# A change to a kernel

A Trainium2 kernel in Tile. Each change is traced through the code before it is run; then its result is given, and at the end why.

## The inputs

From the reference program:

~~~python
D_MODEL = 1024
BATCH = 1
SEQ = 1024
DEPTH = 1
DEC_BATCH = 1
DEC_SEQ = 256
PAST_LEN = 128
GRID_W = 64
GDN_HEADS = 4
GDN_DK = 128
GDN_DV = 128
CONV_K = 5
CHUNK = 64
ATT_HEADS = 4
ATT_KV_HEADS = 2
ATT_HD = 128
ATT_GROUP = ATT_HEADS // ATT_KV_HEADS
Q_BLOCK = 128
ROPE_THETA = 10000.0
D_FF = 4 * D_MODEL
EPS = 1e-6
GDN_QK = GDN_HEADS * GDN_DK
GDN_VW = GDN_HEADS * GDN_DV
GDN_CONV_W = 2 * GDN_QK + GDN_VW
ATT_Q = ATT_HEADS * ATT_HD
ATT_KV = ATT_KV_HEADS * ATT_HD
MIX_WIDTH = GDN_VW + ATT_Q
IN_SIZES = (GDN_CONV_W, GDN_VW, GDN_HEADS, GDN_HEADS, GDN_HEADS, GDN_HEADS, ATT_Q, ATT_KV, ATT_KV)
IN_WIDTH = sum(IN_SIZES)
kernel_name = "hybrid_bidir_gdn_axial_gqa_encoder"
_drawn_inputs = setup_inputs
def setup_inputs(seed: int = 0) -> dict:
    key = jax.random.key(seed)
    ks = jax.random.split(key, 20)
    f32 = jnp.float32
    def gain(k, shape):
        return 1.0 + 0.1 * jax.random.normal(k, shape, f32)
    dt = jnp.exp(jax.random.uniform(ks[6], (DEPTH, 2, GDN_HEADS), f32, math.log(0.001), math.log(0.1)))
    dt_bias = dt + jnp.log(-jnp.expm1(-dt))
    A_log = jnp.log(jax.random.uniform(ks[7], (DEPTH, 2, GDN_HEADS), f32, 1.0, 16.0))
    return {
        "x_prompt": jax.random.normal(ks[0], (BATCH, SEQ, D_MODEL), f32),
        "x_sample": jax.random.normal(ks[1], (DEC_BATCH, DEC_SEQ, D_MODEL), f32),
        "norm_mix_pre": gain(ks[2], (DEPTH, D_MODEL)),
        "w_in": jax.random.normal(ks[3], (DEPTH, D_MODEL, IN_WIDTH), f32) * D_MODEL ** -0.5,
        "conv_w": jax.random.normal(ks[4], (DEPTH, CONV_K, GDN_CONV_W), f32) * CONV_K ** -0.5,
        "A_log_f": A_log[:, 0],
        "A_log_b": A_log[:, 1],
        "dt_bias_f": dt_bias[:, 0],
        "dt_bias_b": dt_bias[:, 1],
        "gdn_norm_w": gain(ks[8], (DEPTH, GDN_DV)),
        "q_norm_w": gain(ks[9], (DEPTH, ATT_HD)),
        "k_norm_w": gain(ks[10], (DEPTH, ATT_HD)),
        "w_out": jax.random.normal(ks[11], (DEPTH, MIX_WIDTH, D_MODEL), f32) * MIX_WIDTH ** -0.5,
        "norm_mix_post": gain(ks[12], (DEPTH, D_MODEL)),
        "norm_mlp_pre": gain(ks[13], (DEPTH, D_MODEL)),
        "w_up": jax.random.normal(ks[14], (DEPTH, D_MODEL, D_FF), f32) * D_MODEL ** -0.5,
        "w_down": jax.random.normal(ks[15], (DEPTH, D_FF, D_MODEL), f32) * D_FF ** -0.5,
        "norm_mlp_post": gain(ks[16], (DEPTH, D_MODEL)),
    }
def setup_inputs(seed=0):
    import zlib
    import numpy as np
    out = dict(_drawn_inputs(seed))
    spreads = {}
    factors = {'q_norm_w': 3.855, 'k_norm_w': 3.766}
    for name, (base, spread) in spreads.items():
        noise = np.random.default_rng([zlib.crc32(name.encode()), seed]).standard_normal(out[name].shape)
        drawn = base * np.exp(spread * noise) if base else spread * noise
        out[name] = __import__('jax').numpy.asarray(drawn.astype(out[name].dtype))
    for name, factor in factors.items():
        out[name] = (out[name] * factor).astype(out[name].dtype)
    return out
~~~

## The kernel

This version passes the check below. Parts that the changes do not touch are left out, as marked.

~~~python
import math
from contextlib import ExitStack
import numpy as np
import concourse.bass as bass
import concourse.tile as tile
from concourse import mybir
F32 = mybir.dt.float32
F32R = mybir.dt.float32r
BF16 = mybir.dt.bfloat16
I32 = mybir.dt.int32
AF = mybir.ActivationFunctionType
ALU = mybir.AluOpType
AX = mybir.AxisListType
PSUM = bass.MemoryType.PSUM
DRAM = bass.MemoryType.DRAM
DM = 1024
NT = 10
TOK = 1280
NPR = 8
H = 4
KD = 8
FF = 4096
EPS = 1e-6
MAGIC = float(0x5F3759DF)
SEQS = ((0, 8), (8, 2))
Q = 2
LA = 15
VP = 2
NPB = 2
WI = 11
UT = 8
ORDER = (
    "K0 K0 K0 K0 E0 E0 E0 E0 K1 E0 K1 S0 K1 K1 L0 E1 E1 V0 V0 E1 E1 L0 E1 K2 K2 K2 K2 E2 E2 E2 V1 E2 E2 "
    "V1 S1 K3 S2 K3 K3 L1 L1 V2 K3 L2 V2 V3 V3 E3 L2 a0 a0 E3 E3 a4 E3 E3 a4 S3 L3 a5 L3 a5 a6 a6 a1 a1 "
    "a2 a2 a3 a3 a7 a7"
)
def consts():
    idx = np.arange(128)
    ident = np.eye(128, dtype=np.float32)
    lt = (idx[:, None] < idx[None, :]).astype(np.float32)
    le = (idx[:, None] <= idx[None, :]).astype(np.float32)
    cst = np.concatenate([ident, lt, lt.T, le, le.T], axis=1)
    t = np.arange(1024)
    inv = 10000.0 ** (-np.arange(32, dtype=np.float64) / 32)
    row = inv[:, None] * (t // 64)[None, :]
    col = inv[:, None] * (t % 64)[None, :]
    cos = np.concatenate([np.cos(row)] * 2 + [np.cos(col)] * 2)
    sin = np.concatenate([-np.sin(row), np.sin(row), -np.sin(col), np.sin(col)])
    rope = np.stack([cos, sin], axis=1).astype(np.float32)
    return np.ascontiguousarray(cst), np.ascontiguousarray(rope)
def build(ctx, tc, I, O):
    nc = tc.nc
    V, S, G, T, SP = nc.vector, nc.scalar, nc.gpsimd, nc.tensor, nc.sync
    def pool(name, bufs=1, side=None, space=None):
        kw = {}
        if side:
            kw["side"] = side
        if space is not None:
            kw["space"] = space
        return tc.tile_pool(name=name, bufs=bufs, **kw)
    def f32(ap):
        return ap.bitcast(F32)
    def split(hi, lo, src, heng=None, leng=None):
        (S.copy if heng is None else heng)(hi, src)
        (V if leng is None else leng).tensor_tensor(lo, src, f32(hi), ALU.subtract)
    def rsqrt(p, out, ss, n, inv_n, tag, x_out=None):
        x = x_out if x_out is not None else p.tile([128, n], F32, tag=f"{tag}x", name=f"{tag}x")
        xh = p.tile([128, n], F32, tag=f"{tag}h", name=f"{tag}h")
        y = p.tile([128, n], F32, tag=f"{tag}y", name=f"{tag}y")
        t = p.tile([128, n], F32, tag=f"{tag}t", name=f"{tag}t")
# ... lines 71 to 74 left out
        for i in range(3):
            if n == 1:
                V.scalar_tensor_tensor(t, y, xh, y, ALU.mult, ALU.mult)
            else:
                V.tensor_tensor(t, y, y, ALU.mult)
                V.tensor_tensor(t, t, xh, ALU.mult)
            V.scalar_tensor_tensor(out if i == 2 else y, t, 1.5, y, ALU.add, ALU.mult)
    const = ctx.enter_context(pool("const"))
    gcs = ExitStack()
    gc = gcs.enter_context(pool("gc", side="right"))
    ps = ctx.enter_context(pool("ps", space=PSUM))
    pst = ExitStack()
    ps2 = [pst.enter_context(pool("ps2", space=PSUM))]
    dr = ctx.enter_context(pool("dr", space=DRAM))
    eps = const.tile([128, 1], F32, name="eps")
    G.memset(eps, EPS)
    z_d = dr.tile([TOK, 512], F32, name="z_d")
    aqkv_d = [dr.tile([128, TOK], F32, name=f"aqkv{j}_d") for j in range(6)]
    arot_d = [dr.tile([128, TOK], F32, name=f"arot{j}_d") for j in range(8)]
    scale = 128.0 ** -0.5
    og_d = dr.tile([TOK, 512], F32, name="og_d")
    vis_d = [dr.tile([128, NT, 9, 128], F32, name=f"vis{h}_d") for h in range(H)]
    oT_d = dr.tile([128, NT, 4, 128], F32, name="oT_d")
    x1_d = dr.tile([TOK, DM], F32, name="x1_d")
    def mm_tile(name="mm"):
        return ps.tile([128, 512], F32, tag="mm", name=name, bufs=3)
    def b_tile(tag, bufs, own=None):
        def get(name=None):
            return (own or ps2[0]).tile([128, 512], F32, tag=tag, name=name or tag, bufs=bufs)
        return get
    tr_tile = b_tile("tr", 2, ps)
    tq_tile = b_tile("tq", 1)
    iv_tile = b_tile("iv", 1)
    at_tile = b_tile("at", 1)
    ch_tile = b_tile("ch", 2)
    po_tile = b_tile("po", 1)
    pd_tile = b_tile("pd", 3)
    def x_rows(t):
        return I["x_prompt"][t * 128:(t + 1) * 128] if t < NPR else I["x_sample"][(t - NPR) * 128:(t - NPR + 1) * 128]
    def y_rows(t):
        return O["y_prompt"][t * 128:(t + 1) * 128] if t < NPR else O["y_sample"][(t - NPR) * 128:(t - NPR + 1) * 128]
    tstack = ExitStack()
    tp_ = tstack.enter_context(pool("tp"))
    hstack = ExitStack()
    hp = hstack.enter_context(pool("hp"))
    h_hi = hp.tile([128, KD, TOK], F32R, name="h_hi")
    h_lo = hp.tile([128, KD, TOK], F32R, name="h_lo")
    gates = gc.tile([128, NT, 16], F32, name="gates")
# ... lines 123 to 126 left out
    def x_load(t):
        x = xs.tile([128, DM], F32, tag="x", name="x", bufs=3)
        SP.dma_start(out=x, in_=x_rows(t))
        return x
    x = x_load(0)
    ident = const.tile([128, 128], F32, name="ident")
    SP.dma_start(out=ident, in_=I["c_cst"][:, 0:128])
    wpre = xs.tile([128, DM], F32, name="wpre")
    SP.dma_start(out=wpre, in_=I["norm_mix_pre"].partition_broadcast(128))
    def to_T(p, xn, d_hi, d_lo, t):
        for g in range(2):
            tp = tr_tile("xt")
            for k in range(4):
                T.transpose(tp[:, k * 128:(k + 1) * 128], xn[:, (g * 4 + k) * 128:(g * 4 + k + 1) * 128], ident)
            src = tp.rearrange("p (k c) -> p k c", k=4)
            hi = d_hi[:, g * 4:g * 4 + 4, t * 128:(t + 1) * 128]
            lo = d_lo[:, g * 4:g * 4 + 4, t * 128:(t + 1) * 128]
            split(hi, lo, src)
    def x_proc(t, x):
        junk = xs.tile([128, DM], F32, tag="junk", name="junk", bufs=1)
        ss = xs.tile([128, 1], F32, tag="ss", name="ss", bufs=3)
        S.activation(junk, x, AF.Square, accum_out=ss)
        rs = xs.tile([128, 1], F32, tag="rs", name="rs", bufs=3)
        rsqrt(xs, rs, ss, 1, 1.0 / DM, "n0")
        xn = xs.tile([128, DM], F32, tag="xn", name="xn", bufs=2)
        V.scalar_tensor_tensor(xn, x, rs, wpre, ALU.mult, ALU.mult)
        to_T(xs, xn, h_hi, h_lo, t)
    w_in = I["w_in"]
    def load_block(segs):
        wts = []
        for k in range(KD):
            raw = xp.tile([128, 512], F32, tag="wraw", name="wraw", bufs=4)
# ... lines 159 to 162 left out
            whi = xp.tile([128, 512], F32R, tag="whi", name="whi", bufs=8)
            wlo = xp.tile([128, 512], F32R, tag="wlo", name="wlo", bufs=8)
# ... lines 165 to 167 left out
    def nat_mm(t, wts):
        tk = slice(t * 128, (t + 1) * 128)
        pm = mm_tile("pn")
        for k in range(KD):
            whi, wlo = wts[k]
            T.matmul(pm, lhsT=h_hi[:, k, tk], rhs=whi, start=(k == 0), stop=False)
            T.matmul(pm, lhsT=h_hi[:, k, tk], rhs=wlo, start=False, stop=False)
            T.matmul(pm, lhsT=h_lo[:, k, tk], rhs=whi, start=False, stop=(k == KD - 1))
        return pm
    def nat_z(t, wts):
        tk = slice(t * 128, (t + 1) * 128)
        pm = nat_mm(t, wts)
        th = xp.tile([128, 512], F32, tag="th", name="th", bufs=2)
        S.activation(th, pm, AF.Tanh, scale=0.5)
        zs = xp.tile([128, 4, 128], F32, tag="zs", name="zs", bufs=2)
        V.scalar_tensor_tensor(zs.rearrange("p a b -> p (a b)"), th, 1.0, pm, ALU.add, ALU.mult)
        G.tensor_tensor(zs, zs, gw[:, None, :].to_broadcast([128, 4, 128]), ALU.mult)
        SP.dma_start(out=z_d[tk], in_=zs.rearrange("p a b -> p (a b)"))
    x_proc(0, x)
    wz = load_block([(1536, 512)])
    gw = gc.tile([128, 128], F32, name="gw")
    SP.dma_start(out=gw, in_=I["gdn_norm_w"].partition_broadcast(128))
# ... lines 190 to 194 left out
    incl = gc.tile([128, 2, 128], F32, name="incl")
    SP.dma_start(out=incl, in_=I["c_cst"][:, 384:640].rearrange("p (a b) -> p a b", a=2))
    m_le, m_ge = incl[:, 0], incl[:, 1]
    strict = gc.tile([128, 2, 128], F32R, name="strict")
    G.dma_start(out=strict, in_=I["c_cst"][:, 128:384].rearrange("p (a b) -> p a b", a=2))
    r_lt, r_gt = strict[:, 0], strict[:, 1]
    m_lt, m_gt = f32(r_lt), f32(r_gt)
    identr = gc.tile([128, 128], F32R, name="identr")
    V.tensor_copy(identr, ident)
    nmask = gc.tile([128, 2, 128], F32R, name="nmask")
    V.tensor_scalar(nmask, f32(strict), -1e30, None, ALU.mult)
    ones1 = gc.tile([128, 1], F32, name="ones1")
    G.memset(ones1, 1.0)
    ssa = gc.tile([128, 6, NT], F32, name="ssa")
    rsa = const.tile([128, 6, NT], F32, name="rsa")
    nsa = const.tile([128, 4, NT], F32, name="nsa")
    nw = gc.tile([128, 2, 2], F32, name="nw")
    rows = xp.tile([60, 128], F32, name="rows")
    SP.dma_start(out=rows, in_=I["conv_w"].rearrange("k (c p) -> (k c) p", p=128))
    nrow = xp.tile([2, 2, 128], F32, name="nrow")
    for i, nm in enumerate(("q_norm_w", "k_norm_w")):
        SP.dma_start(out=nrow[i:i + 1, 0], in_=I[nm][None, :])
# ... lines 217 to 224 left out
    cw = gc.tile([128, 5, 12], F32, name="cw")
    V.tensor_scalar(cw.rearrange("p k c -> p (k c)"), pw[:, 0:60], 0.5, None, ALU.mult)
    gw_raw = xp.tile([128, KD, 16], F32, name="gw_raw")
    SP.dma_start(out=gw_raw, in_=w_in[:, 2048:2064].rearrange("(k p) c -> p k c", p=128))
    gw2 = xp.tile([128, KD, 32], F32R, name="gw2")
    split(gw2[:, :, 0:16], gw2[:, :, 16:32], gw_raw)
    for t0, n in ((0, 512), (512, 512), (1024, 256)):
# ... lines 232 to 236 left out
        gT = xp.tile([32, 512], F32, tag="gT", name="gT", bufs=2)
# ... lines 238 to 242 left out
        pv = pt[:, :m * 32].rearrange("p (j c) -> p j c", j=m)
        tmp = xp.tile([128, 4, 16], F32, tag="gtmp", name="gtmp", bufs=2)
# ... lines 245 to 251 left out
    ab = gt.tile([128, 2, 8], F32, name="ab")
    for i, nm in enumerate(("A_log_f", "A_log_b", "dt_bias_f", "dt_bias_b")):
        SP.dma_start(out=ab[:, i // 2, (i % 2) * 4:(i % 2) * 4 + 4], in_=I[nm].partition_broadcast(128))
    na = gt.tile([128, 8], F32, name="na")
    S.activation(na, ab[:, 0], AF.Exp)
    V.tensor_scalar(na, na, -1.0, None, ALU.mult)
    NG = NT * 8
    beta = gc.tile([128, NT, 8], F32, name="beta")
    gg = gt.tile([128, NT, 8], F32, name="gg")
    gtmp = gt.tile([128, 4, NT, 8], F32, name="gtmp2")
# ... lines 262 to 281 left out
    gr = gc.tile([128, 2, NT, 8], F32R, name="gr")
    split(gr[:, 0], gr[:, 1], gg)
    ones = gt.tile([128, 128], F32, name="ones")
    G.memset(ones, 1.0)
    cum = gc.tile([128, 3, NT, 8], F32, name="cum")
    pc = tr_tile("pc")[:, 0:240].rearrange("p (a t c) -> p a t c", a=3, t=NT)
    for d in range(2):
        gd = gg[:, :, 4 * d:4 * d + 4]
# ... lines 290 to 292 left out
    negc = gc.tile([128, NT, 8], F32, name="negc")
    V.tensor_scalar(negc, cum[:, 0], -1.0, None, ALU.mult)
    gts.close()
    gp = gst.enter_context(pool("gp", side="right"))
    rqa = gc.tile([128, H, NT], F32, name="rqa")
    sca = gc.tile([128, H, NT, 2], F32, name="sca")
    X64 = gp.tile([128, NT, 64], F32, name="X64")
    G.memset(X64, 0.0)
    def col(t):
        return slice(t * 128 + (2 if t >= NPR else 0), t * 128 + (2 if t >= NPR else 0) + 128)
    def proj_T(c, dst, segs):
        wts = []
        for g in range(2):
            raw = tp_.tile([128, 4, 128], F32, tag="wraw", name="wraw", bufs=2)
            SP.dma_start(out=raw, in_=w_in[g * 512:(g + 1) * 512, c:c + 128].rearrange("(k p) c -> p k c", p=128))
            whi = tp_.tile([128, 4, 128], F32R, tag="whi", name="whi", bufs=3)
            wlo = tp_.tile([128, 4, 128], F32R, tag="wlo", name="wlo", bufs=3)
            split(whi, wlo, raw)
            wts.append((whi, wlo))
        for t0, n, c0 in segs:
            pm = mm_tile("pt")
            for k in range(KD):
                whi, wlo = (w[:, k % 4] for w in wts[k // 4])
                T.matmul(pm[:, :n], lhsT=whi, rhs=h_hi[:, k, t0:t0 + n], start=(k == 0), stop=False)
                T.matmul(pm[:, :n], lhsT=whi, rhs=h_lo[:, k, t0:t0 + n], start=False, stop=False)
                T.matmul(pm[:, :n], lhsT=wlo, rhs=h_hi[:, k, t0:t0 + n], start=False, stop=(k == KD - 1))
            S.copy(dst[:, c0:c0 + n], pm[:, :n])
    def sum_sq(p, tp, n, ss):
        for j in range(n):
            junk = p.tile([128, 128], BF16, tag="gj", name="gj", bufs=1)
            S.activation(junk, tp[:, j * 128:(j + 1) * 128], AF.Square, accum_out=ss[:, j:j + 1])
    att = {}
    def att_proj(j):
        if not att:
            rope = gp.tile([128, 2, 1282], F32, tag="qk", name="rope", bufs=2)[:, :, 0:1024]
            SP.dma_start(out=rope, in_=I["c_rope"])
            att[0] = rope
        rope = att[0]
        c = (2064 + j * 128, 2576 + (j - 4) * 128, 2832 + (j - 6) * 128)[max(0, j - 2) // 2]
        raw = tp_.tile([128, TOK], F32, tag="cp", name="araw", bufs=2)
        proj_T(c, raw, ((0, 512, 0), (512, 512, 512), (1024, 256, 1024)))
        if j < 6:
            SP.dma_start(out=aqkv_d[j], in_=raw)
            xw = tp_.tile([128, TOK], F32, tag="cy", name="axw", bufs=1)
            for b in range(4):
                SP.dma_start(out=xw[b * 32:b * 32 + 32], in_=aqkv_d[j][(b ^ 1) * 32:(b ^ 1) * 32 + 32])
        yield
        for t0 in range(0, NT, 4):
            n = min(4, NT - t0)
            tp = at_tile("at")
            for i in range(n):
                T.transpose(tp[:, i * 128:(i + 1) * 128], raw[:, (t0 + i) * 128:(t0 + i + 1) * 128], ident)
            if j < 6:
                sum_sq(gp, tp, n, ssa[:, j, t0:t0 + n])
            else:
                cs = slice(t0 * 128, (t0 + n) * 128)
                vn = gp.tile([128, 512], F32, tag="kn", name="avn", bufs=3)[:, :n * 128]
                S.copy(vn, tp[:, :n * 128])
                SP.dma_start(out=arot_d[j][:, cs], in_=vn)
        if j >= 6:
            return
        rs = rsa[:, j]
        rsqrt(gp, rs, ssa[:, j], NT, 1.0 / 128, "na")
        w = nw[:, j // 4]
        for c0, n in ((0, 1024), (1024, 256)):
            cs = slice(c0, c0 + n)
            V.scalar_tensor_tensor(raw[:, cs], raw[:, cs], w[:, 0:1], rope[:, 0, :n], ALU.mult, ALU.mult)
            V.scalar_tensor_tensor(xw[:, cs], xw[:, cs], w[:, 1:2], rope[:, 1, :n], ALU.mult, ALU.mult)
        G.tensor_tensor(raw, raw, xw, ALU.add)
        if j >= 4:
            for t0 in range(0, NT, 4):
                n = min(4, NT - t0)
                pr = at_tile("prk")
                for i in range(n):
                    T.matmul(pr[:, i * 128:(i + 1) * 128], lhsT=rs[:, t0 + i:t0 + i + 1].to_broadcast([128, 128]), rhs=ident,
                             start=True, stop=True)
                cs = slice(t0 * 128, (t0 + n) * 128)
                V.tensor_tensor(raw[:, cs], raw[:, cs], pr[:, :n * 128], ALU.mult)
        else:
            V.tensor_scalar(rs, rs, scale, None, ALU.mult)
            V.tensor_scalar(nsa[:, j], rs, -1.0, None, ALU.mult)
        SP.dma_start(out=arot_d[j], in_=raw)
    def conv_proj(ct, dst):
        cp = tp_.tile([128, 1286], F32, tag="cp", name="cp", bufs=2)
        for c0 in (0, 1026, 1284):
            G.memset(cp[:, c0:c0 + 2], 0.0)
        proj_T(ct * 128, cp, ((0, 512, 2), (512, 512, 514), (1024, 256, 1028)))
        yield
        y = tp_.tile([128, 1282], F32, tag="cy", name="cy", bufs=1)
        S.activation(y, cp[:, 0:1282], AF.Copy, scale=cw[:, 0, ct:ct + 1])
        S.activation(dst, cp[:, 4:1286], AF.Copy, scale=cw[:, 4, ct:ct + 1])
        for i in range(1, 4):
            V.scalar_tensor_tensor(y, cp[:, i:i + 1282], cw[:, i, ct:ct + 1], y, ALU.mult, ALU.add)
        G.tensor_tensor(y, y, dst, ALU.add)
        S.activation(dst, y, AF.Tanh)
        V.scalar_tensor_tensor(dst, dst, 1.0, y, ALU.add, ALU.mult)
    qks, irks, Cs, Rms = {}, {}, {}, {}
    def gdn_qk(h):
        qk = gp.tile([128, 2, 1282], F32, tag="qk", name="qk", bufs=2)
        qks[h] = qk
        yield from conv_proj(4 + h, qk[:, 1])
        ssq = gp.tile([128, 2, NT], F32, tag="ssq", name="ssq", bufs=2)
        for t0 in range(0, NT, 4):
            n = min(4, NT - t0)
            tp = tq_tile("kt")
            for j in range(n):
                T.transpose(tp[:, j * 128:(j + 1) * 128], qk[:, 1, col(t0 + j)], ident)
            sum_sq(gp, tp, n, ssq[:, 1, t0:t0 + n])
            for d in range(2):
                kn = gp.tile([128, 4, 128], F32, tag="kn", name="kn", bufs=3)
                for j in range(n):
                    S.activation(kn[:, j], tp[:, j * 128:(j + 1) * 128], AF.Copy,
                                 scale=cum[:, 1, t0 + j, 4 * d + h:4 * d + h + 1])
                SP.dma_start(out=vis_d[h][:, t0:t0 + n, 6 - 4 * d], in_=kn[:, :n])
        yield
        yield from conv_proj(h, qk[:, 0])
        for t0 in range(0, NT, 4):
            n = min(4, NT - t0)
            tp = tq_tile("qt")
            for j in range(n):
                T.transpose(tp[:, j * 128:(j + 1) * 128], qk[:, 0, col(t0 + j)], ident)
            sum_sq(gp, tp, n, ssq[:, 0, t0:t0 + n])
        for a in range(2):
            SP.dma_start(out=vis_d[h][:, 0:NPR, 3 + a], in_=qk[:, a, 0:1024].rearrange("p (t c) -> p t c", c=128))
            SP.dma_start(out=vis_d[h][:, NPR:, 3 + a], in_=qk[:, a, 1026:1282].rearrange("p (t c) -> p t c", c=128))
        xq = gp.tile([128, 2, NT], F32, tag="xq", name="xq", bufs=2)
        rqk = gp.tile([128, 2, NT], F32, tag="rqk", name="rqk", bufs=2)
        fl = lambda a: a.rearrange("p c t -> p (c t)")
        rsqrt(gp, fl(rqk), fl(ssq), 2 * NT, 1.0, "ng", x_out=fl(xq))
        rq = rqa[:, h]
        V.tensor_scalar(rq, rqk[:, 0], 128.0 ** -0.5, None, ALU.mult)
        irk = gp.tile([128, NT], F32, tag="irk", name="irk", bufs=2)
        V.tensor_tensor(irk, xq[:, 1], rqk[:, 1], ALU.mult)
        rk2 = gp.tile([128, NT], F32, tag="rk2", name="rk2", bufs=2)
        V.tensor_tensor(rk2, rqk[:, 1], rqk[:, 1], ALU.mult)
        sc = sca[:, h]
        for d in range(2):
            V.tensor_tensor(sc[:, :, d], beta[:, :, 4 * d + h], rk2, ALU.mult)
        irks[h] = irk
    def gdn_v(h):
        vT = gp.tile([128, 1282], F32, tag="vT", name="vT", bufs=1)
        yield from conv_proj(8 + h, vT)
        irk = irks[h]
        for t0 in range(0, NT, 4):
            n = min(4, NT - t0)
            tp = tq_tile("vt")
            for j in range(n):
                T.transpose(tp[:, j * 128:(j + 1) * 128], vT[:, col(t0 + j)], ident)
            vn = gp.tile([128, 4, 128], F32, tag="kn", name="vn", bufs=3)
            for j in range(n):
                S.activation(vn[:, j], tp[:, j * 128:(j + 1) * 128], AF.Copy, scale=irk[:, t0 + j:t0 + j + 1])
            SP.dma_start(out=vis_d[h][:, t0:t0 + n, 5], in_=vn[:, :n])
    def gdn_e(h):
        qk, sc = qks[h], sca[:, h]
        C = gp.tile([128, NT, 2, 128], F32, tag="C", name="C", bufs=2)
        for t0, n in ((0, 2), (2, 2), (4, 2), (6, 2), (8, 2)):
            E = gp.tile([128, 2, 2, 128], F32, tag="E", name="E", bufs=2)
            pe = tr_tile("pe").rearrange("p (d j c) -> p d j c", d=2, j=2)
            for d in range(2):
                T.matmul(pe[:, d], lhsT=identr, rhs=nmask[:, 1 - d:2 - d].to_broadcast([128, 2, 128]), start=True, stop=False)
                R = gp.tile([128, 2, 2, 128], F32R, tag="ER", name="ER", bufs=1)
                (G if d == 0 else V).tensor_tensor(
                    R, incl[:, d][:, None, None, :].to_broadcast([128, 2, 2, 128]),
                    f32(gr[:, :, t0:t0 + 2, 4 * d + h])[:, :, :, None].to_broadcast([128, 2, 2, 128]), ALU.mult)
# ... lines 457 to 459 left out
            A = gp.tile([128, 2, 2, 128], F32, tag="A", name="A", bufs=1)
            for j in range(n):
                t = t0 + j
                pk = tr_tile("pk")
                T.matmul(pk[:, 0:256], lhsT=qk[:, 1, col(t)], rhs=qk[:, :, col(t)], start=True, stop=True)
                V.tensor_tensor(A[:, j], E[:, :, j], pk[:, None, 0:128].to_broadcast([128, 2, 128]), ALU.mult)
                for d in range(2):
                    V.scalar_tensor_tensor(C[:, t, d], pk[:, 128:256], sc[:, t, d:d + 1], E[:, d, j], ALU.mult, ALU.mult)
            SP.dma_start(out=vis_d[h][:, t0:t0 + n, 0], in_=A[:, :, 1])
            SP.dma_start(out=vis_d[h][:, t0:t0 + n, 7], in_=A[:, :, 0])
            if t0 < 8:
                yield
        Cs[h] = C
    def gdn_sub(h):
        C = Cs[h]
        Cc = gp.tile([128, 2, NT, 32], F32, tag="Cc", name="Cc", bufs=1)
        for b in range(4):
            bs = slice(32 * b, 32 * b + 32)
            S.mul(Cc[bs], C[bs, :, :, bs].rearrange("p t d c -> p d t c"), -1.0)
        Ct = gp.tile([128, NT, 32], F32, tag="Ct", name="Ct", bufs=1)
        V.transpose(Ct.rearrange("p t c -> p (t c)"), Cc[:, 0].rearrange("p t c -> p (t c)"))
        c_d = dr.tile([128, 2, NT, 32], F32, tag="c_d", name="c_d", bufs=2)
        SP.dma_start(out=c_d[:, 0], in_=Ct)
        SP.dma_start(out=c_d[:, 1], in_=Cc[:, 1])
        Rm = gp.tile([80, 32, 32], F32, tag="Rm", name="Rm", bufs=2)
        for b in range(4):
            SP.dma_start(out=Rm[20 * b:20 * b + 20], in_=c_d[32 * b:32 * b + 32].rearrange("j d t i -> (d t) j i"))
        G.memset(Rm.rearrange("p a b -> p (a b)")[:, 0:1024:33], 1.0)
        for p in range(31, 0, -1):
            n = 32 - p
            prod = gp.tile([80, 256], F32, tag="prod", name="prod", bufs=2)
            pv = prod[:, :p * n].rearrange("q (j c) -> q j c", j=p)
            V.tensor_tensor(pv, Rm[:, p, 0:p][:, :, None].to_broadcast([80, p, n]), Rm[:, p:p + 1, p:].to_broadcast([80, p, n]), ALU.mult)
            V.tensor_tensor(Rm[:, 0:p, p:], Rm[:, 0:p, p:], pv, ALU.add)
            G.memset(Rm[:, p, 0:p], 0.0)
        Rms[h] = Rm
        yield
    def gdn_lev(h):
        C, Rm = Cs[h], Rms[h]
        r_d = dr.tile([80, 32, 32], F32, tag="r_d", name="r_d", bufs=2)
        SP.dma_start(out=r_d, in_=Rm)
        Rc = gp.tile([128, 2, NT, 32], F32, tag="Rc", name="Rc", bufs=1)
        for b in range(4):
            bs = slice(32 * b, 32 * b + 32)
            SP.dma_start(out=Rc[bs].rearrange("j d t i -> j (d t) i"), in_=r_d[20 * b:20 * b + 20].rearrange("n j i -> j n i"))
        Rt = gp.tile([128, 2, NT, 32], F32, tag="Rt", name="Rt", bufs=1)
        fl4 = lambda a: a.rearrange("p d t c -> p (d t c)")
# ... lines 507 to 509 left out
        def blk(b, n=32):
            return slice(n * b, n * b + n)
        SD = (((0, 1), (2, 3)), ((1, 0), (3, 2)))
        ph = iv_tile("ph")[:, 0:320].rearrange("p (t c) -> p t c", t=NT)
        for t in range(NT):
            for d in range(2):
                for s, e in SD[d]:
                    T.matmul(ph[blk(e), t], lhsT=C[blk(s), t, d, blk(e)], rhs=Xc[d][blk(s), t], start=True, stop=True)
        Hs = gp.tile([128, NT, 32], F32, tag="Hs", name="Hs", bufs=1)
        S.copy(Hs, ph)
        py = iv_tile("py")[:, 0:320].rearrange("p (t c) -> p t c", t=NT)
        for t in range(NT):
            for d in range(2):
                for s, e in SD[d]:
                    T.matmul(py[blk(s), t], lhsT=Hs[blk(e), t], rhs=Yc[d][blk(e), t], start=True, stop=True)
        px = iv_tile("px")[:, 0:320].rearrange("p (t c) -> p t c", t=NT)
        for t in range(NT):
            for d in range(2):
# ... lines 528 to 539 left out
        H2 = gp.tile([128, NT, 64], F32, tag="H2", name="H2", bufs=1)
        for t0 in (0, 5):
# ... lines 542 to 547 left out
        for t0 in (0, 5):
# ... lines 549 to 555 left out
        SP.dma_start(out=vis_d[h][:, :, 1], in_=C[:, :, 1])
        SP.dma_start(out=vis_d[h][:, :, 8], in_=C[:, :, 0])
    FN = dict(K=gdn_qk, V=gdn_v, E=gdn_e, S=gdn_sub, L=gdn_lev, a=att_proj)
# ... lines 559 to 567 left out
    gp = gst.enter_context(pool("gs", side="right"))
    def vis_load(h, i, ts):
        both = []
        for d in range(2):
            vis = gp.tile([128, 6, 128], F32, tag="vis", name="vis", bufs=10)
            src = vis_d[h][:, ts[d], 3 - 3 * d:9 - 3 * d]
            for a, b in ((0, 6),) if i else ((2, 6),) if d == 0 else ((0, 3), (5, 6)):
                SP.dma_start(out=vis[:, a:b], in_=src[:, a:b])
            both.append(vis)
        return both
# ... lines 578 to 580 left out
    def load_rot(j, c0, n, hi, lo, leng):
        x = ap.tile([128, 512], F32, tag="ax", name="ax", bufs=3)[:, :n]
        SP.dma_start(out=x, in_=arot_d[j][:, c0:c0 + n])
        split(hi, lo, x, leng=leng)
    def load_k(kv):
        hi = ap.tile([128, TOK], F32R, tag="k_hi", name="k_hi", bufs=2)
        lo = ap.tile([128, TOK], F32R, tag="k_lo", name="k_lo", bufs=2)
        for c0, n in ((0, 512), (512, 512), (1024, 256)):
            load_rot(4 + kv, c0, n, hi[:, c0:c0 + n], lo[:, c0:c0 + n], V)
        return hi, lo
    def load_v(kv):
        hi = ap.tile([128, NT, 128], F32R, tag="v_hi", name="v_hi", bufs=2)
        lo = ap.tile([128, NT, 128], F32R, tag="v_lo", name="v_lo", bufs=2)
        fl = lambda a: a.rearrange("p t c -> p (t c)")
        for c0, n in ((0, 512), (512, 512), (1024, 256)):
            load_rot(6 + kv, c0, n, fl(hi)[:, c0:c0 + n], fl(lo)[:, c0:c0 + n], V)
        return hi, lo
    def s_tile():
        return ps.tile([128, 512], F32, tag="mm", name="ps_s", bufs=3)
    def p_slots():
        while True:
            for tag, n in (("wraw", 2), ("whi", 3), ("wlo", 3)):
                for _ in range(n):
                    yield tp_.tile([128, 512], F32, tag=tag, name="P", bufs=n)
            for _ in range(NPB):
                yield ap.tile([128, 512], F32, tag="P", name="P", bufs=NPB)
            for tag, n in (("cp", 2), ("cy", 1)):
                for _ in range(n):
                    x = tp_.tile([128, 2, 512], F32, tag=tag, name="P", bufs=n)
                    yield x[:, 0]
                    yield x[:, 1]
    P_slots = p_slots()
    def att_S(k, qc, j, t0, n, q0, q):
# ... lines 614 to 618 left out
        mx = ap.tile([128, 2], F32, tag="mx", name="mx", bufs=4)
        sm = ap.tile([128, 2], F32, tag="sm", name="sm", bufs=4)
# ... lines 621 to 641 left out
    def att_PV(v, t0, n, c, Ps, po):
        v_hi, v_lo = v
        w = len(Ps) * 128
        tp = tr_tile("ptr")
        for i, Pt in enumerate(Ps):
            T.transpose(tp[:, i * 128:(i + 1) * 128], Pt[c // 4][:, c % 4 * 128:c % 4 * 128 + 128], ident)
        p_hi = ap.tile([128, 512], F32R, tag="p_hi", name="p_hi", bufs=3)
        p_lo = ap.tile([128, 512], F32R, tag="p_lo", name="p_lo", bufs=3)
        split(p_hi[:, :w], p_lo[:, :w], tp[:, :w])
        T.matmul(po[:, :w], lhsT=v_hi[:, t0 + c], rhs=p_hi[:, :w], start=(c == 0), stop=False)
        T.matmul(po[:, :w], lhsT=v_hi[:, t0 + c], rhs=p_lo[:, :w], start=False, stop=False)
        T.matmul(po[:, :w], lhsT=v_lo[:, t0 + c], rhs=p_hi[:, :w], start=False, stop=(c == n - 1))
    groups = [(kv, g, t0, n, q0) for kv in range(2) for g in range(2) for t0, n in SEQS for q0 in range(t0, t0 + n, 4)]
    NGR = len(groups)
    ks, vs_, qcs, pend = {}, {}, {}, {}
    def load_q(i):
        kv, g, t0, n, q0 = groups[i]
        w = min(4, n) * 128
        hi = ap.tile([128, 512], F32R, tag="q_hi", name="q_hi", bufs=3)
        lo = ap.tile([128, 512], F32R, tag="q_lo", name="q_lo", bufs=3)
        load_rot(2 * kv + g, q0 * 128, w, hi[:, :w], lo[:, :w], G)
        qcs[i] = (hi, lo)
    def all_S():
        for i, (kv, g, t0, n, q0) in enumerate(groups):
            pend[i] = []
            for q in range(q0, q0 + min(4, n)):
                pend[i].append(att_S(ks[kv], qcs[i], 2 * kv + g, t0, n, q0, q))
                yield
    stream = all_S()
    def open_S(i):
        return sum(len(x) for j, p in pend.items() if j >= i for x in p)
    def need_S(i):
        while i < NGR and len(pend.get(i, ())) < min(4, groups[i][3]):
            next(stream)
# ... lines 676 to 682 left out
    oa = gp.tile([128, NT, H, 128], F32, name="oa")
    seen = {}
    state = {}
    def step(h, q, i, ts, n):
# ... lines 687 to 695 left out
        if i:
# ... lines 697 to 701 left out
            o1 = gp.tile([128, 2, 128], F32, tag="o1", name="o1", bufs=3)
            for d in range(2):
                hd = 4 * d + h
                r = gp.tile([128, 128], F32, tag="r", name="r", bufs=4)
# ... lines 706 to 711 left out
        vt = gp.tile([128, 2, 128], F32, tag="vt", name="vt", bufs=3)
# ... lines 713 to 715 left out
        if not last:
            for d in range(2):
                T.matmul(p3[:, d], lhsT=vs[d][2], rhs=vt[:, d], start=True, stop=True)
            Sn = gp.tile([128, 2, 128], F32, tag="St", name="St", bufs=10)
# ... lines 720 to 741 left out
    def finish(ts):
        zt = gp.tile([128, 2, H, 128], F32, tag="zt", name="zt", bufs=2)
        so = gp.tile([128, 2, H], F32, tag="so", name="so", bufs=2)
        for i, t in enumerate(ts):
            SP.dma_start(out=zt[:, i], in_=z_d[t * 128:(t + 1) * 128].rearrange("p (h c) -> p h c", h=H))
            for h in range(H):
                junk = gp.tile([128, 128], BF16, tag="gj", name="gj", bufs=1)
                S.activation(junk, oa[:, t, h], AF.Square, scale=rqa[:, h, t:t + 1], accum_out=so[:, i, h:h + 1])
        ro = gp.tile([128, 2, H], F32, tag="ro", name="ro", bufs=2)
# ... lines 751 to 758 left out
        for q, (t0, n) in enumerate(SEQS):
# ... lines 760 to 770 left out
    wraw = [wo.tile([128, DM], F32, tag="wo_lo", name=f"wo_raw{k}", bufs=KD + 1) for k in range(KD)]
    for k in range(KD):
        SP.dma_start(out=wraw[k], in_=I["w_out"][k * 128:(k + 1) * 128])
    def convert_w():
        for k in range(KD):
            whi = wo.tile([128, DM], F32R, name=f"wo_hi{k}")
            wlo = wo.tile([128, DM], F32R, tag="wo_lo", name=f"wo_lo{k}", bufs=KD + 1)
            split(whi, wlo, wraw[k])
            wts.append((whi, wlo))
            yield
    wcv = convert_w()
    def out_prep(t):
        tk = slice(t * 128, (t + 1) * 128)
        o_hi = wo.tile([128, 8, 128], F32R, tag="o_hi", name="o_hi", bufs=2)
        o_lo = wo.tile([128, 8, 128], F32R, tag="o_lo", name="o_lo", bufs=2)
        og = wo.tile([128, 512], F32, tag="og", name="og", bufs=1)
        SP.dma_start(out=og, in_=og_d[tk])
        tp = ch_tile("otr")
# ... lines 789 to 791 left out
        oa_t = wo.tile([128, 4, 128], F32, tag="oat", name="oa_t", bufs=1)
        SP.dma_start(out=oa_t, in_=oT_d[:, t])
        split(o_hi[:, 4:8], o_lo[:, 4:8], oa_t)
        return o_hi, o_lo
    wpo = wo.tile([128, DM], F32, name="wpo")
    SP.dma_start(out=wpo, in_=I["norm_mix_post"].partition_broadcast(128))
    def out_mm(t, o_hi, o_lo, p):
        ss = p.tile([128, 3], F32, tag="ss", name="ss", bufs=2)
        mix = p.tile([128, DM], F32, tag="mix", name="mix", bufs=1 if p is wo else 2)
# ... lines 801 to 812 left out
    for i, (kv, g, t0, n, q0) in enumerate(groups):
# ... lines 814 to 831 left out
        ot = ap.tile([128, 512], F32, tag="ot", name="ot", bufs=2)
        S.copy(ot[:, :w], po[:, :w])
        SP.dma_start(out=oT_d[:, q0:q0 + nq, kv * 2 + g], in_=ot[:, :w].rearrange("p (t c) -> p t c", t=nq))
# ... lines 835 to 839 left out
    HT = NT // 2
    HW = HT * 128
    SW = HW // 2
    NP = FF // 256
    ma = ctx.enter_context(pool("ma"))
    u0 = ctx.enter_context(pool("u0"))
    def place(p, i):
        return p, f"p{i}"
    def p_tile5(slot, shape=(4, SW), name="m", dt=F32):
        return slot[0].tile([128, *shape], dt, tag=slot[1], name=name, bufs=1)
    UP = ((0, 0), (1, 1), (4, 5), (5, 6), (3, 4), (6, 2), (2, 3))
# ... lines 851 to 857 left out
    wpm = pp.tile([128, DM], F32, name="wpm")
    SP.dma_start(out=wpm, in_=I["norm_mlp_pre"].partition_broadcast(128))
    def rsqrt_dm(p, ss):
        r = p.tile([128, 4], F32, tag="rsq", name="rsq", bufs=2)
        S.activation(r[:, 0:1], ss, AF.Sqrt, scale=1.0 / DM, bias=eps)
        V.tensor_scalar(r[:, 1:2], ss, -0.5 / DM, -0.5 * EPS, ALU.mult, ALU.add)
        yield
        V.reciprocal(r[:, 0:1], r[:, 0:1])
        V.scalar_tensor_tensor(r[:, 2:3], r[:, 0:1], r[:, 1:2], r[:, 0:1], ALU.mult, ALU.mult)
        V.scalar_tensor_tensor(r[:, 3:4], r[:, 2:3], 1.5, r[:, 0:1], ALU.add, ALU.mult)
        return r[:, 3:4]
    def run(g):
        try:
            while True:
                next(g)
        except StopIteration as e:
            return e.value
    def x_tile(t):
        x = pp.tile([128, DM], F32, tag="x", name="x", bufs=1)
        SP.dma_start(out=x, in_=x_rows(t))
        return x
    def out_norm(t, x, ss, mix):
        tk = slice(t * 128, (t + 1) * 128)
        V.tensor_tensor(ss[:, 0:1], ss[:, 0:1], ss[:, 1:2], ALU.add)
        rs = yield from rsqrt_dm(pp, ss[:, 0:1])
        V.scalar_tensor_tensor(x, mix, rs, x, ALU.mult, ALU.add)
        SP.dma_start(out=x1_d[tk], in_=x)
        S.activation(mix, x, AF.Square, accum_out=ss[:, 2:3])
        yield
        rs = yield from rsqrt_dm(pp, ss[:, 2:3])
        V.scalar_tensor_tensor(mix, x, rs, wpm, ALU.mult, ALU.mult)
    def halves(t):
        c0 = t % HT * 128
        for i in range(2):
            lo, n = max(c0, i * SW), min(c0 + 128, i * SW + SW) - max(c0, i * SW)
            if n > 0:
                yield i, slice(lo - i * SW, lo - i * SW + n), slice(lo - c0, lo - c0 + n)
# ... lines 895 to 914 left out
    def prep_m(j, i, leng=None):
        mh[j, i] = p_tile5(h_slot[j, i], name="mh", dt=F32R)
        ml[j, i] = p_tile5(mspare[0], name="ml", dt=F32R)
        split(mh[j, i], ml[j, i], mc[j, i], leng=leng)
        mtag[j, i], mspare[0] = mspare[0], m_slot[j, i]
    NF = 6
    PASSES = [*((p, (0,)) for p in range(NF)), *((p, (0, 1)) for p in range(NF, NP)), *((p, (1,)) for p in range(NF))]
    raws = {}
    def up_raw(n):
        p = PASSES[n][0]
        raws[n] = (u1 if n % 2 else u0).tile([128, KD, 256], F32, tag="uraw", name="uraw", bufs=1)
        SP.dma_start(out=raws[n], in_=I["w_up"][:, p * 256:(p + 1) * 256].rearrange("(k p) c -> p k c", p=128))
    NM = 6
# ... lines 928 to 969 left out
    def p_tile():
        nprod[0] += 1
        return (pd_tile, pd_tile, pd_tile, mm_tile, mm_tile, mm_tile, tr_tile, tr_tile)[(nprod[0] - 1) % 8]("pd")
    r_d = [dr.tile([128, NP, HW], F32, name=f"r{j}_d") for j in range(7)]
    a21_d = dr.tile([128, Q, HW], F32, name="a21_d")
    seq = [(n, i) for n in range(len(PASSES)) for i in range(7)]
    ua = {}
    def up_sums(n):
        a11, a12, a21, a22 = (raws[n][:, k:k + 4, f:f + 128] for f in (0, 128) for k in (0, 4))
        s = [uw.tile([128, 4, 128], F32, tag=f"us{x}", name="us", bufs=1) for x in range(4)]
        ua[n] = [a11, a12, a22, *s]
        eng = V if PASSES[n][1] != (0, 1) else G
        eng.tensor_tensor(s[0], a21, a22, ALU.add)
        eng.tensor_tensor(s[1], s[0], a11, ALU.subtract)
        eng.tensor_tensor(s[2], a11, a21, ALU.subtract)
        eng.tensor_tensor(s[3], a12, s[1], ALU.subtract)
    def up_w(n, i):
        if n not in ua:
            up_sums(n)
        hi = uw.tile([128, 4, 128], F32R, tag="uhi", name="uhi", bufs=3)
        lo = uw.tile([128, 4, 128], F32R, tag="ulo", name="ulo", bufs=3)
        split(hi, lo, ua[n][UP[i][0]])
        return hi, lo
    def up_mm(w, b, i):
        pm = p_tile()[:, :SW]
        for k in range(4):
            T.matmul(pm, lhsT=w[0][:, k], rhs=mh[b, i][:, k], start=(k == 0), stop=False)
            T.matmul(pm, lhsT=w[1][:, k], rhs=mh[b, i][:, k], start=False, stop=False)
            T.matmul(pm, lhsT=w[0][:, k], rhs=ml[b, i][:, k], start=False, stop=(k == 3))
        return pm
    def u_tile(tag):
        return ur.tile([128, SW], F32, tag=tag, name=tag, bufs=2)
    def relu2(x):
        S.activation(x, x, AF.Relu)
        S.activation(x, x, AF.Square)
# ... lines 1005 to 1007 left out
        def out(j, x):
            SP.dma_start(out=r_d[j][:, p, h * SW:h * SW + SW], in_=x)
# ... lines 1010 to 1048 left out
    DN = ((0, "b11", ((1, 1), (0, 0))), (1, "b21", ((0, 0),)), (5, "t3", ((1, 1), (0, 1))), (6, "b22", ((0, 1),)),
          (3, "t1", ((1, 1), (1, 0))), (2, "t4", ((1, 0),)), (4, "t2", ((1, 1),)))
    NC = NP // Q
    PART = [NP - Q - Q * n for n in range(NC)]
    NS = 7 * (NC - 1)
    slots = {}
    def ring(name, n, shape, dt=F32):
        return p_tile5(slots[name][n % len(slots[name])], shape, name, dt)
# ... lines 1057 to 1078 left out
    def r_src(n, s):
        return r_d[DN[s % 7][0]][:, PART[n]:PART[n] + Q]
    def down_r(s):
        fr[s] = ring("fr", s, (Q, HW))
        SP.dma_start(out=fr[s], in_=r_src(s // 7, s))
    def w_split(n, name, hi):
        raw, slot = db[n].pop(name)
        lo = p_tile5(db[n]["spare"], (Q, 512), "dl", F32R)
        split(hi, lo, raw, leng=G)
        db[n]["spare"] = slot
        return hi, lo
    def down_prep(s):
        n, i = divmod(s, 7)
        fo[s] = hi, lo = ring("fhi", s, (Q, HW), F32R), ring("flo", s, (Q, HW), F32R)
        S.copy(hi, fr[s])
        if i % 2:
            G.tensor_tensor(lo, fr[s], f32(hi), ALU.subtract)
        dw[s] = w_split(n, DN[i][1], ring("dhi", s, (Q, 512), F32R))
        yield
        if i % 2 == 0:
            V.tensor_tensor(lo, fr[s], f32(hi), ALU.subtract)
        del fr[s]
    def half(t, d):
        return acc[t][:, d * 512:(d + 1) * 512]
    seen_acc = set()
    def prod(r, w, c, targets):
        pm = p_tile()
        tk = slice(c * 128, c * 128 + 128)
# ... lines 1107 to 1163 left out
    acc = [ac.tile([128, DM], F32, name=f"acc{t}") for t in range(NT)]
    lrow, lwt, lraw = {}, {}, {}
    lslots = []
    def last_row(x):
        src = a21_d if x == (1, 0) else r_d[{(0, 0): 0, (0, 1): 1, (1, 1): 2}[x]][:, :Q]
        raw = (u0, u1)[len(lrow) % 2].tile([128, Q, HW], F32, tag="uraw", name="lr", bufs=1)
        SP.dma_start(out=raw, in_=src)
        lrow[x] = hi, lo = [p_tile5(lslots.pop(0), (Q, HW), "lrow", F32R) for _ in range(2)]
        split(hi, lo, raw)
    def last_w(x):
        raw, slot = lraw[x]
        lwt[x] = hi, lo = [p_tile5(lslots.pop(0), (Q, 512), "lwt", F32R) for _ in range(2)]
        split(hi, lo, raw, leng=G)
        lslots.append(slot)
# ... lines 1178 to 1207 left out
    SP.dma_start(out=wpf, in_=I["norm_mlp_post"].partition_broadcast(128))
    def rows_of(c, h):
        for g in range(2):
            lo, hi = max(c * 128, g * SW), min(c * 128 + 128, g * SW + SW)
            if hi > lo:
                t0 = g * HW + h * SW + lo - g * SW
                yield slice(lo - c * 128, hi - c * 128), t0, t0 + hi - lo
    def y_out(t0, t1, cs):
        return O["y_prompt"][t0:t1, cs] if t1 <= NPR * 128 else O["y_sample"][t0 - NPR * 128:t1 - NPR * 128, cs]
    def x1_tiles(c):
        x = (u1, u0)[c % 2].tile([128, 2, DM], F32, tag="uraw", name="x1", bufs=1)
        for h in range(2):
            for rs, t0, t1 in rows_of(c, h):
                SP.dma_start(out=x[rs, h], in_=x1_d[t0:t1])
        return x
    def fix(c):
        G.tensor_tensor(half(c, 1), half(c + HT, 1), half(c, 1), ALU.subtract)
        G.tensor_tensor(half(c + HT, 0), half(c + HT, 1), half(c + HT, 0), ALU.subtract)
    def rest(c, h, ss):
        t = c + h * HT
        last = (c, h) == (HT - 1, 1)
        r = ac.tile([128, 4], F32, tag="rsq", name="rsq", bufs=3)
# ... lines 1230 to 1250 left out
    for c in range(HT):
        tk = slice(c * 128, c * 128 + 128)
        for h in range(2):
            ss = ac.tile([128, 2], F32, tag="ss", name="ss", bufs=3)
# ... lines 1255 to 1273 left out
_INS = [
# ... lines 1275 to 1277 left out
_OUTS = {"y_prompt": (1024, DM), "y_sample": (256, DM)}
def kernel(**inputs):
# ... lines 1280 to 1282 left out
    arrays, I, O = {}, {}, {}
    cst, rope = consts()
    host = {k: np.ascontiguousarray(inputs[k][0]) for k in _INS}
    host["c_cst"], host["c_rope"] = cst, rope
    for name, a in host.items():
        arrays[f"in_{name}"] = a
        I[name] = nc.dram_tensor(f"in_{name}", a.shape, F32, kind="ExternalInput").ap()
    for name, shape in _OUTS.items():
        O[name] = nc.dram_tensor(f"out_{name}", shape, F32, kind="ExternalOutput").ap()
# ... lines 1292 to 1297 left out
~~~

## The check

Each version is built for the chip and then run in the instruction-level simulator with its race detector on. The run must end, and the outputs must be finite and agree with the reference within bounds. A version can fail by a data race, a semaphore race, a deadlock, NaN or inf, wrong values, a read of memory that it has not written, or a refusal by the build. The simulator fills memory that was never written with NaN and refuses most reads of bytes that still belong to an earlier tile. Tile gives a tile its slot at its first write; tiles of one tag take their slots in the order in which the code first writes them, while other ready work may be reordered; a deadlock over slots is found when the kernel is built. The race detector takes semaphore waits and drains, with what follows from them, as order. Queue order serves between TensorE's matmuls and transposes, except in the row-tile case below; on another engine it does not order a compute instruction's write after an earlier compute instruction's read, whatever the distance. It also counts as data races, when nothing orders them, two engines on one PSUM bank and 32-partition quadrant, reads included; two matmuls from different row tiles of one tiling mode into one bank and quadrant; and two Pool instructions in which different Q7 cores both read or both write the same 16 partitions, the cores being counted from each operand's start partition. Most reads of SBUF or PSUM bytes last written under another tensor's name are refused, padding included.

## Change 1, to the kernel above

~~~diff
--- before.py
+++ after.py
@@ -30,9 +30,9 @@
 WI = 11
 UT = 8
 ORDER = (
-    "K0 K0 K0 K0 E0 E0 E0 E0 K1 E0 K1 S0 K1 K1 L0 E1 E1 V0 V0 E1 E1 L0 E1 K2 K2 K2 K2 E2 E2 E2 V1 E2 E2 "
-    "V1 S1 K3 S2 K3 K3 L1 L1 V2 K3 L2 V2 V3 V3 E3 L2 a0 a0 E3 E3 a4 E3 E3 a4 S3 L3 a5 L3 a5 a6 a6 a1 a1 "
-    "a2 a2 a3 a3 a7 a7"
+    "K0 K0 K0 V0 K0 K0 V0 E0 K1 E0 V0 E0 E0 K1 E0 K1 a6 K1 K1 a6 E1 a7 E1 E1 a7 E1 E1 V1 S0 K2 S0 V1 S0 K2 S0 V1 S0 K2 "
+    "S0 K2 S0 K2 S0 K3 L0 L1 K3 L0 L1 E2 V2 E2 K3 E2 K3 E2 V2 K3 E2 V2 V3 E3 E3 V3 E3 a4 E3 V3 E3 a4 S1 a5 S1 a5 S1 a0 "
+    "S1 S1 a0 S1 a1 S1 S1 a1 L2 L3 a2 L2 L3 a2 a3 a3"
 )
 def consts():
     idx = np.arange(128)
@@ -103,9 +103,7 @@
             return (own or ps2[0]).tile([128, 512], F32, tag=tag, name=name or tag, bufs=bufs)
         return get
     tr_tile = b_tile("tr", 2, ps)
-    tq_tile = b_tile("tq", 1)
-    iv_tile = b_tile("iv", 1)
-    at_tile = b_tile("at", 1)
+    tq_tile = iv_tile = at_tile = b_tile("fx", 3)
     ch_tile = b_tile("ch", 2)
     po_tile = b_tile("po", 1)
     pd_tile = b_tile("pd", 3)
@@ -390,7 +388,12 @@
     def gdn_qk(h):
         qk = gp.tile([128, 2, 1282], F32, tag="qk", name="qk", bufs=2)
         qks[h] = qk
-        yield from conv_proj(4 + h, qk[:, 1])
+        pk_, pq_ = conv_proj(4 + h, qk[:, 1]), conv_proj(h, qk[:, 0])
+        next(pk_)
+        yield
+        next(pq_)
+        next(pk_, None)
+        yield
         ssq = gp.tile([128, 2, NT], F32, tag="ssq", name="ssq", bufs=2)
         for t0 in range(0, NT, 4):
             n = min(4, NT - t0)
@@ -405,7 +408,8 @@
                                  scale=cum[:, 1, t0 + j, 4 * d + h:4 * d + h + 1])
                 SP.dma_start(out=vis_d[h][:, t0:t0 + n, 6 - 4 * d], in_=kn[:, :n])
         yield
-        yield from conv_proj(h, qk[:, 0])
+        next(pq_, None)
+        yield
         for t0 in range(0, NT, 4):
             n = min(4, NT - t0)
             tp = tq_tile("qt")
@@ -432,6 +436,7 @@
     def gdn_v(h):
         vT = gp.tile([128, 1282], F32, tag="vT", name="vT", bufs=1)
         yield from conv_proj(8 + h, vT)
+        yield
         irk = irks[h]
         for t0 in range(0, NT, 4):
             n = min(4, NT - t0)
@@ -450,17 +455,22 @@
             pe = tr_tile("pe").rearrange("p (d j c) -> p d j c", d=2, j=2)
             for d in range(2):
                 T.matmul(pe[:, d], lhsT=identr, rhs=nmask[:, 1 - d:2 - d].to_broadcast([128, 2, 128]), start=True, stop=False)
-                R = gp.tile([128, 2, 2, 128], F32R, tag="ER", name="ER", bufs=1)
-                (G if d == 0 else V).tensor_tensor(
-                    R, incl[:, d][:, None, None, :].to_broadcast([128, 2, 2, 128]),
-                    f32(gr[:, :, t0:t0 + 2, 4 * d + h])[:, :, :, None].to_broadcast([128, 2, 2, 128]), ALU.mult)
+                R = gp.tile([128, 2, 2, 128], F32R, tag="ER", name="ER", bufs=2)
+                gd = f32(gr[:, :, t0:t0 + 2, 4 * d + h])
+                if d == 0:
+                    for i in range(2):
+                        for j in range(2):
+                            S.activation(R[:, i, j], incl[:, d], AF.Copy, scale=gd[:, i, j:j + 1])
+                else:
+                    V.tensor_tensor(R, incl[:, d][:, None, None, :].to_broadcast([128, 2, 2, 128]),
+                                    gd[:, :, :, None].to_broadcast([128, 2, 2, 128]), ALU.mult)
                 for i in range(2):
                     T.matmul(pe[:, d], lhsT=(r_gt, r_lt)[d], rhs=R[:, i], start=False, stop=(i == 1))
             S.activation(E, pe, AF.Exp)
             A = gp.tile([128, 2, 2, 128], F32, tag="A", name="A", bufs=1)
             for j in range(n):
                 t = t0 + j
-                pk = tr_tile("pk")
+                pk = tq_tile("pk")
                 T.matmul(pk[:, 0:256], lhsT=qk[:, 1, col(t)], rhs=qk[:, :, col(t)], start=True, stop=True)
                 V.tensor_tensor(A[:, j], E[:, :, j], pk[:, None, 0:128].to_broadcast([128, 2, 128]), ALU.mult)
                 for d in range(2):
@@ -470,30 +480,35 @@
             if t0 < 8:
                 yield
         Cs[h] = C
-    def gdn_sub(h):
-        C = Cs[h]
-        Cc = gp.tile([128, 2, NT, 32], F32, tag="Cc", name="Cc", bufs=1)
-        for b in range(4):
-            bs = slice(32 * b, 32 * b + 32)
-            S.mul(Cc[bs], C[bs, :, :, bs].rearrange("p t d c -> p d t c"), -1.0)
-        Ct = gp.tile([128, NT, 32], F32, tag="Ct", name="Ct", bufs=1)
-        V.transpose(Ct.rearrange("p t c -> p (t c)"), Cc[:, 0].rearrange("p t c -> p (t c)"))
-        c_d = dr.tile([128, 2, NT, 32], F32, tag="c_d", name="c_d", bufs=2)
-        SP.dma_start(out=c_d[:, 0], in_=Ct)
-        SP.dma_start(out=c_d[:, 1], in_=Cc[:, 1])
-        Rm = gp.tile([80, 32, 32], F32, tag="Rm", name="Rm", bufs=2)
-        for b in range(4):
-            SP.dma_start(out=Rm[20 * b:20 * b + 20], in_=c_d[32 * b:32 * b + 32].rearrange("j d t i -> (d t) j i"))
-        G.memset(Rm.rearrange("p a b -> p (a b)")[:, 0:1024:33], 1.0)
+    def gdn_sub(pair):
+        Rm = gp.tile([80, 2, 32, 32], F32, tag="Rm", name="Rm", bufs=1)
+        for i in range(2):
+            h = 2 * pair + i
+            C = Cs[h]
+            Cc = gp.tile([128, 2, NT, 32], F32, tag="Cc", name="Cc", bufs=1)
+            for b in range(4):
+                bs = slice(32 * b, 32 * b + 32)
+                S.mul(Cc[bs], C[bs, :, :, bs].rearrange("p t d c -> p d t c"), -1.0)
+            Ct = gp.tile([128, NT, 32], F32, tag="Ct", name="Ct", bufs=1)
+            V.transpose(Ct.rearrange("p t c -> p (t c)"), Cc[:, 0].rearrange("p t c -> p (t c)"))
+            c_d = dr.tile([128, 2, NT, 32], F32, tag="c_d", name="c_d", bufs=2)
+            SP.dma_start(out=c_d[:, 0], in_=Ct)
+            SP.dma_start(out=c_d[:, 1], in_=Cc[:, 1])
+            for b in range(4):
+                SP.dma_start(out=Rm[20 * b:20 * b + 20, i], in_=c_d[32 * b:32 * b + 32].rearrange("j d t i -> (d t) j i"))
+            Rms[h] = Rm[:, i]
+        G.memset(Rm.rearrange("p h a b -> p h (a b)")[:, :, 0:1024:33], 1.0)
+        yield
         for p in range(31, 0, -1):
             n = 32 - p
-            prod = gp.tile([80, 256], F32, tag="prod", name="prod", bufs=2)
-            pv = prod[:, :p * n].rearrange("q (j c) -> q j c", j=p)
-            V.tensor_tensor(pv, Rm[:, p, 0:p][:, :, None].to_broadcast([80, p, n]), Rm[:, p:p + 1, p:].to_broadcast([80, p, n]), ALU.mult)
-            V.tensor_tensor(Rm[:, 0:p, p:], Rm[:, 0:p, p:], pv, ALU.add)
-            G.memset(Rm[:, p, 0:p], 0.0)
-        Rms[h] = Rm
-        yield
+            prod = gp.tile([80, 2, 256], F32, tag="prod", name="prod", bufs=1)
+            pv = prod[:, :, :p * n].rearrange("q h (j c) -> q h j c", j=p)
+            V.tensor_tensor(pv, Rm[:, :, p, 0:p][:, :, :, None].to_broadcast([80, 2, p, n]),
+                            Rm[:, :, p:p + 1, p:].to_broadcast([80, 2, p, n]), ALU.mult)
+            V.tensor_tensor(Rm[:, :, 0:p, p:], Rm[:, :, 0:p, p:], pv, ALU.add)
+            G.memset(Rm[:, :, p, 0:p], 0.0)
+            if p % 5 == 0:
+                yield
     def gdn_lev(h):
         C, Rm = Cs[h], Rms[h]
         r_d = dr.tile([80, 32, 32], F32, tag="r_d", name="r_d", bufs=2)
~~~

### Trace

1. Hunks in order.
 - ORDER: new interleaving of the generators K, V, E, S, L, a.
 - PSUM tags tq, iv, at (one buffer each) become one tag "fx", bufs=3.
 - gdn_qk: two conv_proj generators open together; writes to tag "qk" (bufs=2), "cp" (2), "cy" (1).
 - gdn_v: one more yield.
 - gdn_e: "ER" bufs 1 to 2; d == 0 product moves from G to four `S.activation` calls; `pk` moves from "tr" to "fx".
 - gdn_sub: takes a pair; `Rm` [80,2,32,32] bufs=1, `prod` [80,2,256] bufs=1, seven yields.

2. Do the token counts match the generators?
 gdn_qk has 4 yields, so 5 trips; K0 appears 5 times. gdn_v has 2 yields, 3 trips; V0 appears 3 times. gdn_e has 4 yields, 5 trips. gdn_sub yields once, then at p = 30, 25, 20, 15, 10, 5: 7 yields, 8 trips; S0 and S1 appear 8 times each. att_proj has 1 yield, 2 trips. The driver is partly left out; the counts agree with the printed yields.

3. Are Cs and Rms ready? The fifth E1 precedes the first S0; the fifth E2 and E3 precede S1. L0 and L1 follow the eighth S0. `Rms[h] = Rm[:, i]` is set before the first yield. In "C" (bufs=2), C of E2 follows C0 and C1, whose last readers in L0 and L1 precede the first E2 in code. This closes.

4. PSUM space: before, mm 3 + tr 2 + tq, iv, at 3 = 8 banks. After, mm 3 + tr 2 + fx 3 = 8. The Trainium skill gives 8 banks per partition, so it fits.
 SBUF: Rm was 2 x 4096 B and is 1 x 8192 B; prod was 2 x 1024 B and is 1 x 2048 B; ER grows by 2048 B. The full total cannot be formed.

5. Are the new operands legal? `incl[:, d]` is [128,128] in SBUF and `gd[:, i, j:j + 1]` is a [128,1] scale; ScalarE takes a pointer scale. The four outputs R[:, i, j] cover all of R: i = 0,1, j = 0,1. `gr` and `incl` are written before. Products in gdn_sub: p = 31 gives n = 1, 31 elements; p = 16 gives 16 x 16 = 256, exactly the row; p = 1 gives 31. The diagonal memset covers both h. The row's memset of Rm after the add has its dependence tracked through the tile. This closes.

6. Does "cp" with two buffers hold the two open convolutions? K0#1 takes one, K0#2 takes the second and consumes the first. V0#1 takes the freed one while pq_ keeps the other until K0#4. a6#1 stands between K1#3 and K1#4, again with one held. This closes so long as the K step that consumes a buffer can run.

7. Who uses "qk", bufs=2, in what order of first writes? gdn_qk has `qk = gp.tile([128, 2, 1282], F32, tag="qk", name="qk", bufs=2)`. att_proj, on its first call whatever j is, has `rope = gp.tile([128, 2, 1282], F32, tag="qk", name="rope", bufs=2)` under `if not att:` and then `SP.dma_start(out=rope, in_=I["c_rope"])`.
 In the old ORDER the first a-token was a0, after every K, so the order was qk0, qk1, qk2, qk3, rope. In the new ORDER the first a-token is a6, just after K1#3. The first write of qk(h) is in K#2, by `S.activation(dst, cp[:, 4:1286], AF.Copy, ...)`. New order: qk0, qk1, rope, qk2, qk3.

8. Slots, by hand. qk0 takes slot 0 and qk1 slot 1. rope needs a free slot: qk0's last readers are K0#5 and E0#5, both before a6, so rope takes it. a6 and a7 return at `if j >= 6` without reading rope; its readers are a4, a5 and a0 to a3, late in ORDER, so rope stays live. qk2 takes qk1's slot, since E1#5 precedes K2#2. Then qk3 needs a slot while rope and qk2 are both live.

9. Can qk2 be released before qk3's first write? The code order here is K3#1, L0, L1, K3#2, L0, L1, E2#1, V2#1, E2#2, K3#3, E2#3, K3#4, E2#4, V2#2, K3#5, E2#5. qk2 is read in every E2 trip by `T.matmul(pk[:, 0:256], lhsT=qk[:, 1, col(t)], rhs=qk[:, :, col(t)], ...)`. So the write in K3#2 must wait for work placed later in code.
 Placement alone is not a cycle, since ready work may be reordered. Could all of E2 run ahead? E2#1 and E2#2 could, as far as "fx" goes.

10. "fx" ties them. K3#3 takes three "fx" tiles through `tp = tq_tile("kt")`, first written by `T.transpose(tp[...], qk[:, 1, col(t0 + j)], ident)`, which reads qk3. E2#3, after it in code, takes its "fx" tiles through `pk = tq_tile("pk")`. Tiles of one tag are first written in code order, so the pk of E2#3 waits for the kt of K3#3; kt waits for qk3's data; qk3 waits for a slot; qk2's slot waits for E2#3 to E2#5. That is a cycle.

11. Could the rope slot break it? Its release needs a4, a5, a0 to a3. Each calls `at_tile("at")`, now also "fx", after K3#3 in code, so those are behind the same kt. More copies of "fx" do not help: the blocker is the order of first writes, not the number of free banks. Both exits lead back to qk3.

12. Remaining places. V2#1 takes a "cp" buffer; pk_'s cp of K3 is freed only after the blocked activation, so V2 stalls there as well. It adds to the same stall. No earlier unordered access was found: the new ScalarE and VectorE work goes through tiles whose dependences Tile orders.

13. The finding of steps 7 to 11 holds on every schedule that keeps the order within a tag. It is met while the kernel is built, before any value exists. The forecast is a deadlock over the slots of "qk" and "fx"; the unformed SBUF sum, with only 2 KiB of visible growth, is the small remaining alternative.

Verdict before the run: it deadlocks (chance of passing: 4 in 100).

### Result

The version deadlocked.

~~~text
DeadlockException: Deadlock detected!
Tile cp_3563 (needed by I-3564, InstMemset from kernel.py::376) is waiting for a slot of tag 'cp' (without tag= or offset=, a tile's tag is its name) of pool 'tp' (bufs=2); all of that tag's slots are held by cp_2965, cp_3323.
Tile qk_2964 (needed by I-3419, InstActivation from kernel.py::381) is waiting for a slot of tag 'qk' (without tag= or offset=, a tile's tag is its name) of pool 'gp' (bufs=2); all of that tag's slots are held by qk_2467, rope_1897.
Tile cy_3781 (needed by I-3782, InstActivation from kernel.py::380) is waiting for a slot of tag 'cy' (without tag= or offset=, a tile's tag is its name) of pool 'tp' (bufs=1); all of that tag's slots are held by cy_3417.
Tile pt_3965 (needed by I-3966, InstMatmult from kernel.py::314) is waiting for a slot of tag 'mm' of pool 'ps' (bufs=3); all of that tag's slots are held by pt_3579, pt_3605, pt_3631.
Tile wraw_4433 (needed by I-4434, InstDMACopy from kernel.py::305) is waiting for a slot of tag 'wraw' (without tag= or offset=, a tile's tag is its name) of pool 'tp' (bufs=2); all of that tag's slots are held by wraw_4147, wraw_4427.
Tile whi_4149 (needed by I-4151, InstTensorCopy from kernel.py::64) is waiting for a slot of tag 'whi' (without tag= or offset=, a tile's tag is its name) of pool 'tp' (bufs=3); all of that tag's slots are held by whi_3955, whi_3961, whi_4143.
Tile E_3890 (needed by I-3905, InstActivation from kernel.py::469) is waiting for a slot of tag 'E' (without tag= or offset=, a tile's tag is its name) of pool 'gp' (bufs=2); all of that tag's slots are held by E_3752, E_3790.
Tile pe_4074 (needed by I-4075, InstMatmult from kernel.py::457) is waiting for a slot of tag 'tr' of pool 'ps' (bufs=2); all of that tag's slots are held by pe_3891, pe_4045.
[cut]
~~~

## Trying a fix

Steps 7 to 11 found it: qk_2964 is qk3, while qk_2467 is qk2 and rope_1897 was loaded by a6. Keeping rope away until a4 supplies the slot. Interleaved L pairs likely repeat the slip over bufs=1 tiles and shared X64, so their tokens are regrouped.

~~~diff
--- before.py
+++ after.py
@@ -32,6 +32,6 @@
 ORDER = (
     "K0 K0 K0 V0 K0 K0 V0 E0 K1 E0 V0 E0 E0 K1 E0 K1 a6 K1 K1 a6 E1 a7 E1 E1 a7 E1 E1 V1 S0 K2 S0 V1 S0 K2 S0 V1 S0 K2 "
-    "S0 K2 S0 K2 S0 K3 L0 L1 K3 L0 L1 E2 V2 E2 K3 E2 K3 E2 V2 K3 E2 V2 V3 E3 E3 V3 E3 a4 E3 V3 E3 a4 S1 a5 S1 a5 S1 a0 "
-    "S1 S1 a0 S1 a1 S1 S1 a1 L2 L3 a2 L2 L3 a2 a3 a3"
+    "S0 K2 S0 K2 S0 K3 L0 L0 K3 L1 L1 E2 V2 E2 K3 E2 K3 E2 V2 K3 E2 V2 V3 E3 E3 V3 E3 a4 E3 V3 E3 a4 S1 a5 S1 a5 S1 a0 "
+    "S1 S1 a0 S1 a1 S1 S1 a1 L2 L2 a2 L3 L3 a2 a3 a3"
 )
 def consts():
@@ -322,9 +322,9 @@
     att = {}
     def att_proj(j):
-        if not att:
+        if j < 6 and not att:
             rope = gp.tile([128, 2, 1282], F32, tag="qk", name="rope", bufs=2)[:, :, 0:1024]
             SP.dma_start(out=rope, in_=I["c_rope"])
             att[0] = rope
-        rope = att[0]
+        rope = att.get(0)
         c = (2064 + j * 128, 2576 + (j - 4) * 128, 2832 + (j - 6) * 128)[max(0, j - 2) // 2]
         raw = tp_.tile([128, TOK], F32, tag="cp", name="araw", bufs=2)
~~~

The first writes of "qk" become qk0, qk1, qk2, qk3, rope. At K3#2 qk1 is finished after E1#5, and at a4#1 qk2 is finished after E2#5, so each needed slot is freed by earlier code. The printed lives of cp, cy, C, Rm, irk and vT also close in code order, and every token count is kept. The remaining risks are the SBUF total, with 2 KiB more for ER, and faults in left-out lines that the deadlock hid. Chance of passing: 80 in 100.

The patched version passed the check.

The run confirms that the deadlock is gone and no second fault shows; the patched version was not run on a chip. Loading `rope` at a4 cures the fault. The pairing of L tokens guessed at left-out lines and no run tested it alone, so its need is unproven. It gives up the change's interleaving of L0 with L1 and of L2 with L3. Another place to mend is `ORDER`, with every a6 and a7 token moved behind the first a4 where a4 now stands: that gives `qk` the same order of first writes, though no run tested it. Moving a4 forward instead would not help, since `rope` would still be taken before qk2.

## Why change 1 failed

By the check's rule, tiles of one tag are first written in code order, so a tile taken lazily joins its tag wherever the first call that takes it stands. A holder cannot be released if its last reader needs a tile of another shared tag that comes behind a tile whose first write depends on the waiting tile. When every holder is kept in such a way, the build deadlocks. Before the change `if not att:` was harmless, because a0 was the first attention token and followed every K.

On a chip. The build stops while the instructions are being ordered, so no program exists and nothing reaches a chip.

The trace in hindsight. Steps 7 to 10 decided it, and they hold: the rope between qk1 and qk2, then qk3 tied to E2 through "fx". The message confirms the holders of `qk` and step 12's stall of V2 on "cp", while the "fx" link lies outside its printed part. Step 2 leaned on the partly omitted driver. The patched version passed with "fx", the pair form of `gdn_sub` and the larger ER unchanged, which settles step 13's doubt about space.

To carry over. When a schedule string is reordered, list the first writes of every shared tag again, including tiles taken lazily by whichever call comes first. Then check that at least one holder of each full tag can be released without any work that depends on the waiting tile, be it directly or through the order of first writes in another shared tag.
